# A change to a kernel

A Trainium2 kernel in raw Bass. Each change is traced through the code before it is run; then its result is given, and at the end why.

## The inputs

From the reference program:

~~~python
D_MODEL = 1024
BATCH = 1
SEQ = 512
DEPTH = 2
DEC_BATCH = 1
DEC_SEQ = 64
PAST_LEN = 256
CHUNK = 64
Q_BLOCK = 128
H_A = 8
HD_A = 64
W_A = H_A * HD_A
H_B = 8
HD_B = 64
W_B = H_B * HD_B
H_IDX = 8
D_IDX = 64
MAX_SELECT = 256
N_BUCKETS = 32
MAX_DISTANCE = 128
LN_EPS = 1e-5
ALPHA = (2 * DEPTH) ** 0.25
BETA = (8 * DEPTH) ** -0.25
SB_SCALE = HD_A ** -0.5
ATT_SCALE = HD_B ** -0.5
SPLIT_SIZES = (W_A, W_A, W_A, W_A, W_B, HD_B, HD_B, W_B, H_IDX * D_IDX, D_IDX, H_IDX, D_MODEL, D_MODEL)
D_IN = 4 * W_A + 2 * W_B + 2 * HD_B + H_IDX * D_IDX + D_IDX + H_IDX + 2 * D_MODEL
kernel_name = 'stickbreak_dsa_hybrid_stream_step'
_drawn_inputs = setup_inputs
def setup_inputs(seed: int = 0) -> dict:
    key = jax.random.key(seed)
    ks = jax.random.split(key, 18)
    nrm = jax.random.normal
    f32 = jnp.float32
    col_scale = jnp.concatenate([jnp.full((n,), s, f32) for n, s in zip(
        SPLIT_SIZES, (1.0, 1.0, BETA, 1.0, 1.0, 1.0, BETA, 1.0, 1.0, 1.0, 1.0, 1.0, 1.0))])
    return {
        'x_prompt': nrm(ks[0], (BATCH, SEQ, D_MODEL), f32),
        'x_sample': nrm(ks[1], (DEC_BATCH, DEC_SEQ, D_MODEL), f32),
        'cache_sb_k': nrm(ks[2], (DEPTH, DEC_BATCH, PAST_LEN, H_A, HD_A), f32),
        'cache_sb_v': BETA * nrm(ks[3], (DEPTH, DEC_BATCH, PAST_LEN, H_A, HD_A), f32),
        'cache_dsa_k': nrm(ks[4], (DEPTH, DEC_BATCH, PAST_LEN, HD_B), f32),
        'cache_dsa_v': BETA * nrm(ks[5], (DEPTH, DEC_BATCH, PAST_LEN, HD_B), f32),
        'cache_idx_k': nrm(ks[6], (DEPTH, DEC_BATCH, PAST_LEN, D_IDX), f32),
        'ln_in_g': 1.0 + 0.02 * nrm(ks[7], (D_MODEL,), f32),
        'ln_in_b': 0.02 * nrm(ks[8], (D_MODEL,), f32),
        'w_in': nrm(ks[9], (DEPTH, D_MODEL, D_IN), f32) * (D_MODEL ** -0.5) * col_scale,
        'b_in': 0.02 * nrm(ks[10], (DEPTH, D_IN), f32),
        'w_proj_a': nrm(ks[11], (DEPTH, W_A, D_MODEL), f32) * (W_A ** -0.5),
        'w_proj_b': nrm(ks[12], (DEPTH, W_B, D_MODEL), f32) * (W_B ** -0.5),
        'w_out': nrm(ks[13], (DEPTH, D_MODEL, D_MODEL), f32) * (D_MODEL ** -0.5) * BETA,
        'ln_g': 1.0 + 0.02 * nrm(ks[14], (DEPTH, D_MODEL), f32),
        'ln_b': 0.02 * nrm(ks[15], (DEPTH, D_MODEL), f32),
        'rel_bias': 0.2 * nrm(ks[16], (N_BUCKETS, H_B), f32),
    }
def setup_inputs(seed=0):
    import zlib
    import numpy as np
    out = dict(_drawn_inputs(seed))
    spreads = {}
    factors = {'cache_sb_k': 8.0,
     'cache_sb_v': 8.0,
     'cache_dsa_k': 5.506,
     'cache_dsa_v': 4.447,
     'cache_idx_k': 4.958,
     'ln_in_g': 2.79,
     'ln_in_b': 2.923,
     'w_proj_b': 3.886,
     'rel_bias': 8.0}
    for name, (base, spread) in spreads.items():
        noise = np.random.default_rng([zlib.crc32(name.encode()), seed]).standard_normal(out[name].shape)
        drawn = base * np.exp(spread * noise) if base else spread * noise
        out[name] = __import__('jax').numpy.asarray(drawn.astype(out[name].dtype))
    for name, factor in factors.items():
        out[name] = (out[name] * factor).astype(out[name].dtype)
    return out
~~~

## The kernel

This version passes the check below. Parts that the changes do not touch are left out, as marked.

~~~python
import numpy as np
import concourse.bass as bass
from concourse import mybir
from contextlib import ExitStack
D = 1024
DEPTH = 2
SEQ = 512
DEC = 64
PAST = 256
TOK = DEC + SEQ
KEYS = PAST + TOK
NH = 8
# ... lines 13 to 16 left out
ALPHA = (2 * DEPTH) ** 0.25
# ... lines 18 to 22 left out
HALF = TOK // 2
# ... lines 24 to 40 left out
UNITS = ([("KI", 0)] + [("QI", m) for m in range(4)] + [("KV", 0)]
# ... lines 42 to 45 left out
U = {x: n for n, x in enumerate(UNITS)}
N_WO = U[("WO", 0)]
N_G = U[("GB", 0)]
# ... lines 49 to 54 left out
assert NC % 2 == 0 and NU % 2 == 0
FIRST_UNIT = [sum(c[2] for c in CHUNKS[:n]) for n in range(NC + 1)]
DMAS = [2 if c[0] == "PR" else 1 for c in CHUNKS]
SLOT_DMAS = [sum(DMAS[n] for n in range(s, NC, 2)) for s in range(2)]
# ... lines 59 to 65 stand in the diff
NG = GROUP[-1] + 2
assert NG % 2 == 0
SUMS = ("A21+A22", "S1-A11", "A12-S2", "A11-A21")
# ... lines 69 to 75 stand in the diff
QUARTERS += [("WO", q, i) for q in range(4) for i in range(2)]
# ... lines 77 to 95 stand in the diff
def groups_through(u):
    return GROUP[u] + (2 if UNITS[u][0] == "PR" else 1)
def act_evacs(u):
    return sum(1 for k, _ in UNITS[:u] if k not in ("PR", "GA", "GB"))
N_EV = act_evacs(N_WO)
BIAS_COL = {"QA": 0, "KA": 4, "VA": 8, "GA": 12, "QB": 16, "KV": 20, "GB": 21, "QI": 25, "KI": 29, "RA": 30, "RB": 38}
NBIAS = 46
TILES = [(128 * i, 128) for i in range(4)] + [(SEQ, DEC)]
# ... lines 104 to 118 left out
    at = sum(128 * (j + 1) for j in range(i))
# ... lines 120 to 129 left out
A_UNITS = 8
Y_ORDER = [4, 5, 6, 7, 0, 1, 2, 3]
# ... lines 132 to 139 left out
def build(nc, A, outs):
# ... lines 141 to 147 left out
    with ctx:
        def sb(name, shape, dt):
            return ctx.enter_context(nc.sbuf_tensor(name, shape, dt))
        def sem(name):
            return ctx.enter_context(nc.semaphore(name))
# ... lines 153 to 158 left out
        xT_hi = sb("xT_hi", [128, K8, TOK], f32r)
# ... lines 160 to 163 left out
        qy = sb("qy", [128, 8, TOK], f32)
# ... lines 165 to 169 left out
        before = sb("before", [128, 640], bf16)
# ... lines 171 to 197 left out
        with ExitStack() as layout:
            layout.enter_context(nc.sbuf_tensor("below_keys", [128, PAIRS * SEQ + PAIRS * 2 * DEC + PAIRS * KEYS + 7 * W], f32))
            kb_hi, kb_lo, ki_hi, ki_lo = (layout.enter_context(nc.sbuf_tensor(n, [128, KEYS], f32r))
                                          for n in ("kb_hi", "kb_lo", "ki_hi", "ki_lo"))
        with ExitStack() as layout:
            wo_hi = layout.enter_context(nc.sbuf_tensor("wo_hi", [128, 4, 1024], f32r))
# ... lines 204 to 211 stand in the diff
            n = int(np.prod(shape))
            assert at + n <= REGION, (at, n)
            v = attn[:, at:at + n]
            if len(shape) == 2:
# ... lines 216 to 253 left out
        ps = ctx.enter_context(nc.psum_tensor("ps", [128, 8, 512], f32))
# ... lines 255 to 287 left out
        s_grp = sem("dense_group_done")
        s_ev = sem("dense_evacuated")
# ... lines 290 to 338 left out
        s_ylo_v = sem("last_y_low_parts_by_vector")
        s_ylo = sem("y_lo_ready")
        s_mul = sem("merge_step")
        s_mhi = sem("merged_hi_ready")
        s_mlo = sem("merged_lo_ready")
        s_qhi_w = sem("weight_quarter_hi_ready")
        s_qlo_w = sem("weight_quarter_lo_ready")
        s_qdone = sem("weight_quarter_used")
        s_whi = sem("second_w_out_hi_ready")
        s_wlo = sem("second_w_out_lo_ready")
        s_wsum = sem("weight_sums_ready")
        s_tf = sem("token_sum_steps")
        s_th = sem("token_sum_hi_ready")
        s_st = sem("block_products_combined")
# ... lines 353 to 358 stand in the diff
        s_spare = sem("sqrt_table_loaded")
        s_rstd = sem("rstd_ready")
        s_scaled = sem("x_times_g")
# ... lines 362 to 387 left out
        def unit_views(u):
            kind, _ = UNITS[u]
            c = CHUNK_OF[u]
            at = u - FIRST_UNIT[c]
            k8 = raw[c % 2][:, :].rearrange("p (k c) -> p k c", k=8)
            if kind == "WO":
                src = raw[c % 2][:, :].rearrange("p (k c) -> p k c", k=4)[:, 2 * at:2 * at + 2, :]
                j, q = divmod(u - N_WO, 4)
                dst = [(y[:, q, :] if j else x[(q + 1) % 2][:, :]).rearrange("p (k c) -> p k c", k=2)
                       for x, y in ((w_hi, wo_hi), (w_lo, wo_lo))]
            else:
                cols = HD + NH if kind == "KI" else 128
                src = k8[:, :, 128 * at:128 * at + cols]
                dst = [x[u % 2][:, :].rearrange("p (k c) -> p k c", k=8)[:, :, 0:cols] for x in (w_hi, w_lo)]
            return src, dst[0], dst[1]
        t3 = stage[:, :, :].rearrange("p a n -> p (a n)")[:, 0:4 * HALF].rearrange("p (k n) -> p k n", k=4)
        t24 = x_nat[:, :, :].rearrange("p a n -> p (a n)")[:, 12 * HALF:16 * HALF].rearrange("p (k n) -> p k n", k=4)
# ... lines 405 to 410 left out
        def quarter_views(Q):
            kind, n, i = QUARTERS[Q]
            cols = slice(512 * (Q % 2), 512 * (Q % 2) + 512)
            hi, lo = (x[Q % 4 // 2][:, cols] for x in (w_hi, w_lo))
# ... lines 415 to 417 left out
            hi, lo = (x.rearrange("p (k c) -> p k c", k=4) for x in (hi, lo))
# ... lines 419 to 424 left out
        def sig_slot(kind, m):
            return (4 if (m // 2) % 2 else 0) + (2 if kind == "RB" else 0) + m % 2
        def y_row(i):
            return 4 + i if i < 4 else i - 4
        def y_head(act, L, i):
            if i == Y_ORDER[0]:
                act.wait_ge(s_va_st, L * 32 + 32)
            act.wait_ge(s_gate, L * 8 + Y_ORDER.index(i) + 1)
# ... lines 433 to 503 left out
        def _(pe):
            mm = nc.tensor.matmul
# ... lines 506 to 531 left out
            def x_transpose(L, t):
                t0, n = TILES[t]
                for kk in range(2):
# ... lines 535 to 538 left out
                    elif L:
                        pe.wait_ge(s_res, (L - 1) * 10 + i + 1)
# ... lines 541 to 545 left out
            for L in range(DEPTH):
                def wait_evacuated(g):
                    if g >= 2:
                        u = max(n for n in range(T0) if GROUP[n] <= g - 2)
                        if UNITS[u][0] == "PR":
                            pe.wait_ge(s_mul, L * 16 + 2 * UNITS[u][1] + g - 2 - GROUP[u] + 1)
                        else:
                            pe.wait_ge(s_ev, L * N_EV + act_evacs(u) + (UNITS[u][0] not in ("GA", "GB")))
                def product(g, stationary, moving, rows_out, bank=None):
                    n = len(stationary)
                    for half in range(2):
                        out = ps[0:rows_out, (2 * (g % 2) if bank is None else bank) + half, 0:HALF]
                        for k in range(n):
                            (ah, al), (bh, bl) = stationary[k], moving[k]
                            for i, (a, b) in enumerate(((ah, bh), (ah, bl), (al, bh))):
                                last = mm(out, a, b[:, HALF * half:HALF * (half + 1)],
                                          start=(k == 0 and i == 0), stop=(k == n - 1 and i == 2))
                    last.then_inc(s_grp, 1)
                def dense(u):
                    kind, m = UNITS[u]
                    pe.wait_ge(s_lo, L * T0 + u + 2)
                    _, hi, lo = unit_views(u)
                    st = [(hi[:, k, :], lo[:, k, :]) for k in range(8)]
                    if kind == "PR":
# ... lines 570 to 581 stand in the diff
                            for i, (a, b) in enumerate(((hi, xT_hi), (hi, xT_lo), (lo, xT_hi))):
                                last = mm(out, a[:, k, :], b[:, k, QI_AT:TOK], start=(k == 0 and i == 0),
                                          stop=(k == 7 and i == 2))
                        last.then_inc(s_grp, 1)
                        return
                    mv = [(xT_hi[:, k, :], xT_lo[:, k, :]) for k in range(8)]
                    product(GROUP[u], st, mv, HD + NH if kind == "KI" else 128)
                def front(u, half):
                    if half == 0:
                        pe.wait_ge(s_lo, L * T0 + u + 2)
# ... lines 592 to 594 left out
                    if L:
                        pe.wait_ge(s_res, L * 10 - (2 if u == 0 else 0))
                    _, hi, lo = unit_views(u)
# ... lines 598 to 605 left out
                    if half:
                        last.then_inc(s_grp, 1)
# ... lines 608 to 622 left out
                pe.wait_ge(s_ev, L * N_EV + 1)
# ... lines 624 to 658 left out
                def dense_with_scores(u, s):
# ... lines 660 to 662 left out
                    _, hi, lo = unit_views(u)
# ... lines 664 to 744 left out
                def qa_group(n, ks):
# ... lines 746 to 755 left out
                    _, hi, lo = unit_views(u)
# ... lines 757 to 781 left out
                def stick_transpose(p):
# ... lines 783 to 789 left out
                    for hh in range(2):
                        for i, at, nk in A_TILES[c]:
                            for b in range(i + 1):
                                src = (256 if c == 2 else 512) * hh + at + 128 * b
                                bank, dst = (2, src) if c == 2 else (2 + hh, at + 128 * b)
# ... lines 795 to 825 left out
                def dense_half(n):
                    u = N_G + n // 2
                    if n % 2 == 0:
                        pe.wait_ge(s_lo, L * T0 + u + 2)
# ... lines 830 to 833 left out
                    _, hi, lo = unit_views(u)
# ... lines 835 to 839 left out
                    last.then_inc(s_grp if n % 2 else s_gd, 1)
                pe.wait_ge(s_ev, L * N_EV + act_evacs(N_QA))
# ... lines 842 to 869 left out
                stick_values(NP - 1)
                for u in range(N_G + A_UNITS, T0):
                    dense(u)
# ... lines 873 to 879 stand in the diff
                        pe.wait_ge(s_mul, L * 16 + 2 * n + i // 2 + 1)
                    elif i == 0:
                        pe.wait_ge(s_c11, L * N_PAIR + pair_of(kind, n) + 1)
                    else:
                        pe.wait_ge(s_st, L * 7 * N_PAIR + 7 * pair_of(kind, n) + (0, 2, 6, 4, 5, 7)[i])
                first, second = slice(0, 4), slice(4, 8)
# ... lines 886 to 890 left out
                def quarter_product(Q, out, moving, go_on=False):
                    pe.wait_ge(s_qlo_w, L * NQ + Q + 1)
                    _, hi, lo = quarter_views(Q)
                    bh, bl = moving
                    for k in range(4):
                        for i, (a, b) in enumerate(((hi, bh), (hi, bl), (lo, bh))):
                            last = mm(out, a[:, k, :], b[:, k, :], start=(k == 0 and i == 0 and not go_on),
                                      stop=(k == 3 and i == 2), skip_group_check=True)
                    return last
                def pair_products(kind, J):
                    for i in range(7):
                        if i == 2:
# ... lines 903 to 911 stand in the diff
                def merge_products(m):
                    for i in range(2):
                        for half in range(2):
                            cols = slice(HALF * half, HALF * half + HALF)
                            bank_free("PR", m, 2 * i + half)
# ... lines 917 to 923 stand in the diff
                    merge_products(2 * J + 1)
                def out_products(u, t, bank, first, last_k):
# ... lines 926 to 931 stand in the diff
                                      start=(first and k == 0 and i == 0), stop=(last_k and k == 1 and i == 2),
                                      skip_group_check=True)
                        if t == 4 and u < N_WO + 3:
                            last.then_inc(s_qdone, 1)
                    return last
                for q in range(4):
                    pe.wait_ge(s_qlo_w, L * NQ + Q_WO + 2 * q + 2)
                    pe.wait_ge(s_mlo, L * 8 + 2 * q + 2)
                    for t in range(5):
                        if q == 0 and t % 2 == 0:
                            pe.wait_ge(s_mul, L * 16 + 13 + t // 2)
                        last = out_products(N_WO + q, t, (4, 5, 6, 7, 0)[t], q == 0, q == 3)
                        if q == 3:
                            last.then_inc(s_wo, 1)
                for t in range(5):
                    if t < 2:
                        pe.wait_ge(s_mul, L * 16 + 16)
                    elif t >= 3:
                        pe.wait_ge(s_res, L * 10 + 3 + t)
# ... lines 951 to 958 left out
        def _(act):
            act_f = nc.scalar.activation
            def head_of(L, u):
# ... lines 962 to 967 left out
                elif u < T0:
                    act.wait_ge(s_grp, L * NG + groups_through(u - 2))
                else:
                    act.wait_ge(s_qdone, L * N_USED + Q_WO)
                src, hi, _ = unit_views(u)
                act_f(hi, src, ACT.Copy).then_inc(s_hi if u < T0 else s_whi, 1)
# ... lines 974 to 1048 left out
            for L in range(DEPTH):
                def head(u):
                    head_of(L, u)
                def evacuate(u):
# ... lines 1053 to 1057 left out
                    bank = 2 * (g % 2)
# ... lines 1059 to 1157 left out
                def token_major(j):
# ... lines 1159 to 1161 left out
                    if kind == "KV":
                        dst = kv_nat[:, 0:5, :]
                    elif kind == "KA":
                        dst = stage[:, m % 2, :].rearrange("p (t n) -> p t n", t=5)
# ... lines 1166 to 1169 left out
                    else:
                        if m == 0:
                            act.wait_ge(s_acc, L * NH * N_IDX + NH * N_IDX)
                        dst = v_a[:, 0:5, 128 * m:128 * m + 128]
# ... lines 1174 to 1267 left out
                def quarter_head(Q):
                    kind, n, i = QUARTERS[Q]
                    c = CHUNK_OF[U[(kind, 2 * n if kind in ("RA", "RB") else n)]]
                    if i == 0 and (kind in ("RA", "RB") or n % 2 == 0):
                        act.wait_ge(s_arr[c % 2], L * 16 * SLOT_DMAS[c % 2] + 16 * arrived_at(c))
                    if kind in ("RA", "RB") and ST_LEFT[i][0] == "S":
                        made = (1, 2, 4, 3)[int(ST_LEFT[i][1]) - 1]
                        act.wait_ge(s_wsum, L * 4 * N_PAIR + 4 * pair_of(kind, n) + made)
                    if Q < 4:
                        act.wait_ge(s_grp, L * NG + groups_through(T0 - 2 + Q // 2))
                    else:
                        act.wait_ge(s_qdone, L * N_USED + Q - 3)
                    src, hi, _ = quarter_views(Q)
                    act_f(hi, src, ACT.Copy).then_inc(s_qhi_w, 1)
                def token_sum_hi(dst, src, made):
                    act.wait_ge(s_tf, L * 14 + made)
                    act_f(dst, src, ACT.Copy).then_inc(s_th, 1)
                def merged_hi(m):
                    act.wait_ge(s_pr, L * 8 + m + 1)
                    act_f(late_m_hi[:, m, :], qy[:, sig_slot("RA", m), :], ACT.Copy).then_inc(s_mhi, 1)
                def pair_sigmoids(kind, J, next_quarters):
                    P = pair_of(kind, J)
                    q0 = L * N_USED + QAT[(kind, J, 0)]
                    slot = [qy[:, sig_slot(kind, 2 * J + n), :] for n in range(2)]
# ... lines 1292 to 1302 stand in the diff
                        quarter_head(next_quarters[i])
                        if i == 4:
                            act.wait_ge(s_st, L * 7 * N_PAIR + 7 * P + 4)
                            act_f(slot[0][:, HALF:TOK], slot[0][:, HALF:TOK], ACT.Sigmoid,
                                  bias=bias[:, col[0]:col[0] + 1]).then_inc(s_ev, 1)
                    act.wait_ge(s_st, L * 7 * N_PAIR + 7 * P + 7)
                    act_f(slot[1], slot[1], ACT.Sigmoid, bias=bias[:, col[1]:col[1] + 1]).then_inc(s_ev, 1)
                for n, u in enumerate(range(N_G + A_UNITS, N_G + A_UNITS + 3)):
                    evacuate(u)
# ... lines 1312 to 1331 stand in the diff
                    for m in (2 * J, 2 * J + 1):
                        q = QAT[("PR", m, 0)]
                        quarter_head(q + 4)
                        quarter_head(q + 5)
                        merged_hi(m)
# ... lines 1337 to 1344 left out
        def _(dve):
# ... lines 1346 to 1350 left out
            v.memset(x_nat[DEC:128, 4, :], 0.0).then_inc(s_const_b, 1)
            def layer_norm(L, t):
# ... lines 1353 to 1357 left out
                v.scalar_tensor_tensor(row, row, mean_var[:, t, 0:1], gb[:, 0, :], ALU.subtract,
                                       ALU.mult).then_inc(s_scaled, 1)
# ... lines 1360 to 1363 left out
                for half, signal in ((slice(0, 512), s_x0), (slice(512, D), s_x)):
                    v.scalar_tensor_tensor(x_nat[:, t, half], x_nat[:, t, half], rstd[:, t:t + 1], gb[:, 1, half],
                                           ALU.mult, ALU.add).then_inc(signal, 1)
            def x_rest(L, t):
                t0, n = TILES[t]
                for kk in range(2):
# ... lines 1370 to 1372 left out
                    v.tensor_tensor(xT_lo[:, 4 * kk:4 * kk + 4, t0:t0 + n],
                                    ps[:, 4 + i % 4, 0:4 * n].rearrange("p (k n) -> p k n", k=4), hi,
                                    ALU.subtract).then_inc(s_xlo, 1)
# ... lines 1376 to 1388 left out
            def first_x_rest(i):
                dve.wait_ge(s_xhi, i + 1)
                src, hi = first_views(i)
                if i < 8:
                    pair, b = divmod(i, 4)
                    lo = xT_lo[:, 2 * b:2 * b + 2, 256 * pair:256 * pair + 256]
                else:
                    lo = xT_lo[:, 4 * (i - 8):4 * (i - 8) + 4, SEQ:TOK]
# ... lines 1397 to 1407 left out
            def first_rest(u):
                dve.wait_ge(s_hi, u + 1)
                src, hi, lo = unit_views(u)
# ... lines 1411 to 1435 left out
            for L in range(DEPTH):
# ... lines 1437 to 1562 left out
                def mask_z(p):
# ... lines 1564 to 1572 left out
                    def both(a):
# ... lines 1574 to 1595 left out
                def gate_half(n):
# ... lines 1597 to 1599 left out
                    if n % 2:
                        dve.wait_ge(s_grp, L * NG + groups_through(N_G + n // 2))
# ... lines 1602 to 1606 left out
                    v.tensor_scalar(gate[:, i, HALF * (n % 2):HALF * (n % 2) + HALF], ps[:, 4 + n % 2, 0:HALF],
                                    bias[:, col:col + 1], None, ALU.add).then_inc(s_gh, 1)
                def ya_out(m):
                    dve.wait_ge(s_av, L * NP + A_CHUNKS * m + A_CHUNKS)
                    v.tensor_copy(qy[:, 4 + m, SEQ:TOK], ps[:, 7, 0:DEC]).then_inc(s_ya, 1)
                    v.tensor_copy(qy[:, 4 + m, 0:SEQ], ps[:, 6, :]).then_inc(s_ya, 1)
                b11, b12 = ([x[:, 0:4, HALF * n:HALF * n + HALF].bitcast(f32) for x in (xT_hi, xT_lo)] for n in range(2))
                b21, b22 = ([x[:, 4:8, HALF * n:HALF * n + HALF].bitcast(f32) for x in (xT_hi, xT_lo)] for n in range(2))
                def token_sum_step(n, out, in0, in1, op):
                    dve.wait_ge(s_tf, L * 14 + n)
                    v.tensor_tensor(out, in0, in1, op).then_inc(s_tf, 1)
                def token_sum_early(n):
                    if n == 0:
                        dve.wait_ge(s_ki_st, L * 32 + 32)
                        dve.wait_ge(s_kv_st, L * 64 + 64)
                        token_sum_step(0, t1[:, :, :], b12[0], b11[0], ALU.subtract)
                    elif n == 1:
                        token_sum_step(1, t1[:, :, :], t1[:, :, :], b12[1], ALU.add)
                    elif n == 2:
                        token_sum_step(2, t1[:, :, :], t1[:, :, :], b11[1], ALU.subtract)
                    elif n == 3:
                        for slot in range(2):
                            dve.wait_ge(s_ka_st[slot], L * 64 + 64)
                        token_sum_step(3, t3, b22[0], b12[0], ALU.subtract)
                    elif n == 4:
                        token_sum_step(4, t3, t3, b22[1], ALU.add)
                    elif n == 5:
                        token_sum_step(5, t3, t3, b12[1], ALU.subtract)
                def token_sums_late():
                    token_sum_step(6, t24, b22[0], t1[:, :, :], ALU.subtract)
                    token_sum_step(7, t24, t24, b22[1], ALU.add)
                    dve.wait_ge(s_th, L * 4 + 1)
                    token_sum_step(8, t1_lo[:, :, :], t1[:, :, :], t1_hi[:, :, :].bitcast(f32), ALU.subtract)
                    dve.wait_ge(s_th, L * 4 + 2)
                    token_sum_step(9, t3_lo[:, :, :], t3, t3_hi[:, :, :].bitcast(f32), ALU.subtract)
# ... lines 1642 to 1647 stand in the diff
                def weight_sums(kind, J, steps):
                    P = pair_of(kind, J)
                    c = CHUNK_OF[U[(kind, 2 * J)]]
                    a11, a12, a21, a22 = (weight_block(J, kind, n) for n in ("A11", "A12", "A21", "A22"))
                    s1, s2, s3, s4 = (weight_sum(n) for n in range(4))
                    done = L * 4 * N_PAIR + 4 * P
                    if 0 in steps:
                        dve.wait_ge(s_arr[c % 2], L * 16 * SLOT_DMAS[c % 2] + 16 * arrived_at(c))
                        if P:
                            dve.wait_ge(s_qlo_w, L * NQ + quarter_of_pair(P - 1) + 4)
                        v.tensor_tensor(s1, a21, a22, ALU.add).then_inc(s_wsum, 1)
                        dve.wait_ge(s_wsum, done + 1)
                        v.tensor_tensor(s2, s1, a11, ALU.subtract).then_inc(s_wsum, 1)
                    if 1 in steps:
                        if P:
                            dve.wait_ge(s_qlo_w, L * NQ + quarter_of_pair(P - 1) + 6)
                        dve.wait_ge(s_wsum, done + 2)
                        v.tensor_tensor(s4, a12, s2, ALU.subtract).then_inc(s_wsum, 1)
                        v.tensor_tensor(s3, a11, a21, ALU.subtract).then_inc(s_wsum, 1)
                def combine(kind, J, steps):
                    P = pair_of(kind, J)
                    at = L * 7 * N_PAIR + 7 * P
                    q0 = L * N_USED + QAT[(kind, J, 0)]
                    one, two = (qy[:, sig_slot(kind, 2 * J + n), :] for n in range(2))
                    acc, c22, c12 = two[:, 0:HALF], two[:, HALF:TOK], one[:, HALF:TOK]
# ... lines 1673 to 1683 stand in the diff
                        dve.wait_ge(s_st, at + 1)
                        v.tensor_tensor(acc, acc, bank(1), ALU.add).then_inc(s_st, 1)
                    if 1 in steps:
                        dve.wait_ge(s_qdone, q0 + 4)
                        dve.wait_ge(s_st, at + 2)
                        v.tensor_tensor(c12, acc, bank(3), ALU.add).then_inc(s_st, 1)
                        dve.wait_ge(s_qdone, q0 + 5)
                        dve.wait_ge(s_st, at + 3)
                        v.tensor_tensor(c12, c12, bank(4), ALU.add).then_inc(s_st, 1)
                    if 2 in steps:
                        dve.wait_ge(s_qdone, q0 + 6)
                        v.tensor_tensor(acc, acc, bank(5), ALU.add).then_inc(s_st, 1)
                        dve.wait_ge(s_st, at + 5)
                        v.tensor_tensor(c22, acc, bank(3), ALU.add).then_inc(s_st, 1)
                        dve.wait_ge(s_qdone, q0 + 7)
                        v.tensor_tensor(acc, acc, bank(6), ALU.add).then_inc(s_st, 1)
# ... lines 1700 to 1724 left out
                gate_half(0)
                sum_later(1)
                for p in range(A_LAG, NP + A_LAG + 1):
                    if p < NP:
# ... lines 1729 to 1736 stand in the diff
                        sum_later(p - 1)
                dve.wait_ge(s_ya, L * 2 * PAIRS + 2 * PAIRS)
                for n, i in enumerate(Y_ORDER):
# ... lines 1740 to 1753 stand in the diff
                    for t in range(5):
                        row = x_nat[:, t, :]
                        v.tensor_tensor(row, row, gain_in, ALU.mult).then_inc(s_x_in, 1)
                    for t in range(5):
                        row = x_nat[:, t, :]
                        dve.wait_ge(s_x_in, t + 1)
                        v.tensor_tensor(row, row, shift_in, ALU.add).then_inc(s_x_in, 1)
                    dve.wait_ge(s_x_in, 10)
                def merge(m):
# ... lines 1763 to 1771 stand in the diff
                        sg = qy[:, sig_slot(kind, m), :].rearrange("p (a n) -> p a n", a=2)
                        v.tensor_tensor(sg, sg, ps[:, bank:bank + 2, 0:HALF], ALU.mult).then_inc(s_mul, 1)
# ... lines 1774 to 1785 stand in the diff
                    weight_sums("RB", J, (1,))
                    combine("RA", J, (2,))
                    combine("RB", J, (0, 1, 2))
                    merge(2 * J)
# ... lines 1790 to 1794 left out
                dve.wait_ge(s_back, L * 16 + 16)
                def residual(j, t):
                    nt = TILES[t][1]
                    n = 5 * j + t
# ... lines 1799 to 1805 stand in the diff
                    residual(0, t)
                dve.wait_ge(s_gb, L * 32 + 32)
                for t in range(6):
# ... lines 1809 to 1814 left out
        def _(pool):
            g = nc.gpsimd
            pool.sem_inc(s_lo, 1)
            for L in range(DEPTH):
                def rest(u):
                    pool.wait_ge(s_hi, L * T0 + u + 1)
                    src, hi, lo = unit_views(u)
                    half = lo.shape[1] // 2
                    g.tensor_tensor(lo[:, 0:half, :], src[:, 0:half, :], hi[:, 0:half, :].bitcast(f32), ALU.subtract)
                    g.tensor_tensor(lo[:, half:, :], src[:, half:, :], hi[:, half:, :].bitcast(f32),
                                    ALU.subtract).then_inc(s_lo, 1)
                if L:
                    rest(0)
                pool.wait_ge(s_lo, L * T0 + 2)
# ... lines 1829 to 1842 left out
                def softmax_query_lo(u):
                    m = UNITS[u][1]
                    pool.wait_ge(s_qhi, L * 8 + 4 + m + 1)
                    g.tensor_tensor(q_lo[:, m, :], qy[:, 4 + m, :], q_hi[:, m, :].bitcast(f32), ALU.subtract).then_inc(s_qblo, 1)
# ... lines 1847 to 1870 left out
                def masked_bias(s):
# ... lines 1872 to 1886 left out
                    g.tensor_tensor(mb[:, far:nk], mask[0:n, mk + far:mk + nk], bn, ALU.add).then_inc(s_mb, 1)
# ... lines 1888 to 1903 left out
                def log_weight(p):
# ... lines 1905 to 1907 left out
                    g.tensor_tensor(z, z, sp_slot[p % 3][:, 0:w], ALU.subtract).then_inc(s_lw, 1)
                rest(N_QA + 5)
                for p in range(NP):
                    log_weight(p)
                    for n in HALVES_AT.get(p + 1, []):
                        if n % 2:
                            rest(N_G + 2 + n // 2)
                for n in range(6, A_UNITS):
                    rest(N_G + 2 + n)
                def y_rest(i):
# ... lines 1918 to 1943 stand in the diff
                    for m in (2 * J, 2 * J + 1):
                        q = QAT[("PR", m, 0)]
                        if L == 0 and m == 6:
                            pool.wait_ge(s_qdone, q)
# ... lines 1948 to 1952 left out
                pool.wait_ge(s_mlo, L * 8 + 8)
# ... lines 1954 to 1957 left out
                for u in range(N_WO + 4, NU):
                    pool.wait_ge(s_whi, L * 4 + u - N_WO - 3)
                    src, hi, lo = unit_views(u)
                    g.tensor_tensor(lo[:, 0, :], src[:, 0, :], hi[:, 0, :].bitcast(f32), ALU.subtract)
                    g.tensor_tensor(lo[:, 1, :], src[:, 1, :], hi[:, 1, :].bitcast(f32), ALU.subtract).then_inc(s_wlo, 1)
# ... lines 1963 to 2002 left out
~~~

## The check

Each version is built for the chip and then run in the instruction-level simulator with its race detector on. The run must end, and the outputs must be finite and agree with the reference within bounds. A version can fail by a data race, a semaphore race, a deadlock, NaN or inf, wrong values, a read of memory that it has not written, or a refusal by the build. The simulator fills memory that was never written with NaN and refuses most reads of bytes that still belong to an earlier tile.

## Change 1, to the kernel above

~~~diff
--- before.py
+++ after.py
@@ -59,7 +59,8 @@
 CHUNK_OF = [n for n, c in enumerate(CHUNKS) for _ in range(c[2])]
 def arrived_at(c):
     return sum(DMAS[n] for n in range(c % 2, c + 1, 2))
-T0 = U[("RA", 2)]
+J0 = 2
+T0 = U[("RA", 2 * J0)]
 GROUP = []
 for _k, _m in UNITS[:T0]:
     GROUP.append(GROUP[-1] + (2 if UNITS[len(GROUP) - 1][0] == "PR" else 1) if GROUP else 0)
@@ -69,7 +70,7 @@
 ST_LEFT = ("A11", "S2", "A12", "S1", "S4", "S3", "A22")
 ST_BANK = (0, 1, 0, 2, 3, 4, 5)
 QUARTERS = []
-for _J in range(1, 4):
+for _J in range(J0, 4):
     QUARTERS += [(k, _J, i) for k in ("RA", "RB") for i in range(7)]
     QUARTERS += [("PR", m, i) for m in (2 * _J, 2 * _J + 1) for i in range(2)]
 Q_WO = len(QUARTERS)
@@ -77,19 +78,19 @@
 NQ = len(QUARTERS)
 N_USED = NQ - 2
 QAT = {x: n for n, x in enumerate(QUARTERS)}
-N_PAIR = 6
-TOKEN_SUM_AT = {13: (0,), 14: (1, 2), 15: (3,)}
+N_PAIR = 2 * (4 - J0)
+PR_BANK = (0, 4, 4, 0)
 def pair_of(kind, J):
-    return 2 * (J - 1) + (kind == "RB")
+    return 2 * (J - J0) + (kind == "RB")
 def quarter_of_pair(P):
-    return QAT[(("RA", "RB")[P % 2], P // 2 + 1, 0)]
+    return QAT[(("RA", "RB")[P % 2], P // 2 + J0, 0)]
 BANK_USES = []
-for _J in range(1, 4):
+for _J in range(J0, 4):
     BANK_USES += [(k, _J, i) for k in ("RA", "RB") for i in range(6)]
     BANK_USES += [("PR", m, 2 * i + h) for m in (2 * _J, 2 * _J + 1) for i in range(2) for h in range(2)]
 BANK_AT = {x: n for n, x in enumerate(BANK_USES)}
 def tail_bank(kind, n, i):
-    return BANK_AT[(kind, n, i)] % 8
+    return (BANK_AT[(kind, n, i)] + 4) % 8
 def quarters_through(c):
     kind, n, _ = CHUNKS[c]
     return QAT[(kind, n, 6)] + 1 if kind in ("RA", "RB") else QAT[(kind, 2 * n + 1, 1)] + 1
@@ -204,8 +205,10 @@
             wo_lo = layout.enter_context(nc.sbuf_tensor("wo_lo", [128, 4, 1024], f32r))
         late_y_hi = sb("late_y_hi", [128, 8, TOK], f32r)
         late_y_lo = sb("late_y_lo", [128, 8, TOK], f32r)
-        late_m_hi = sb("late_m_hi", [128, 8, TOK], f32r)
-        late_m_lo = sb("late_m_lo", [128, 8, TOK], f32r)
+        late_m = sb("late_m", [128, 8, 2 * TOK], f32r)
+        late_m_hi = late_m[:, :, 0:TOK]
+        late_m_both = late_m[:, :, SEQ:TOK + DEC]
+        late_m_lo = late_m[:, :, TOK + DEC:2 * TOK]
         t2_hi = sb("t2_hi", [128, 4, HALF], f32r)
         sb("above_late", [128, REGION - 4 * 8 * TOK - 4 * HALF], f32)
         def view(at, *shape):
@@ -353,6 +356,7 @@
         s_c11 = sem("first_block_out_of_psum")
         s_wo = sem("w_out_tile_done")
         s_res = sem("residual_added")
+        s_res_hi = sem("sample_residual_high_parts_added")
         s_bnst = sem("bn_stats_ready")
         s_mv = sem("mean_var_ready")
         s_std = sem("std_ready")
@@ -570,12 +574,19 @@
                         for i in range(2):
                             if m == 0:
                                 wait_evacuated(GROUP[u] + i)
+                            elif m == 2:
+                                pe.wait_ge(s_mul, L * 16 + 3 + i)
+                            elif m == 3:
+                                pe.wait_ge(s_ev, L * N_EV + act_evacs(U[("RB", 2 + i)]) + 1)
                             pe.wait_ge(s_ylo, L * 6 + 6)
                             pe.wait_ge(s_ylo_v, L * 2 + 2)
                             mv = [(late_y_hi[:, 4 * i + k, :], late_y_lo[:, 4 * i + k, :]) for k in range(4)]
-                            product(GROUP[u] + i, st[4 * i:4 * i + 4], mv, 128, 4 * m + 2 * i)
+                            product(GROUP[u] + i, st[4 * i:4 * i + 4], mv, 128, PR_BANK[m] + 2 * i)
                         return
-                    wait_evacuated(GROUP[u])
+                    if kind == "RA" and m >= 2:
+                        pe.wait_ge(s_mul, L * 16 + m - 1)
+                    else:
+                        wait_evacuated(GROUP[u])
                     if kind == "QI":
                         out = ps[:, 2 * (GROUP[u] % 2), 0:TOK - QI_AT]
                         for k in range(8):
@@ -873,7 +884,7 @@
                 def bank_free(kind, n, i):
                     at = BANK_AT[(kind, n, i)]
                     if at < 8:
-                        pe.wait_ge(s_mul, L * 16 + at // 2 + 1)
+                        pe.wait_ge(s_mul, L * 16 + 4 * J0 - 4 + at // 2 + 1)
                         return
                     kind, n, i = BANK_USES[at - 8]
                     if kind == "PR":
@@ -903,9 +914,9 @@
                             pe.wait_ge(s_st, L * 7 * N_PAIR + 7 * pair_of(kind, J) + 1)
                         else:
                             bank_free(kind, J, ST_BANK[i])
-                        if J == 1 and kind == "RA" and i == 1:
+                        if J == J0 and kind == "RA" and i == 1:
                             pe.wait_ge(s_tf, L * 14 + 11)
-                        if J == 1 and kind == "RA" and i == 6:
+                        if J == J0 and kind == "RA" and i == 6:
                             pe.wait_ge(s_tf, L * 14 + 14)
                         quarter_product(QAT[(kind, J, i)], ps[:, tail_bank(kind, J, ST_BANK[i]), 0:HALF], ST_RIGHT[i],
                                         i == 2).then_inc(s_qdone, 1)
@@ -917,7 +928,7 @@
                             last = quarter_product(QAT[("PR", m, i)], ps[:, tail_bank("PR", m, 2 * i + half), 0:HALF],
                                                    (late_y_hi[:, 4 * i:4 * i + 4, cols], late_y_lo[:, 4 * i:4 * i + 4, cols]))
                         last.then_inc(s_qdone, 1)
-                for J in range(1, 4):
+                for J in range(J0, 4):
                     pair_products("RA", J)
                     pair_products("RB", J)
                     merge_products(2 * J)
@@ -926,6 +937,14 @@
                     t0, nt = TILES[t]
                     _, hi, lo = unit_views(u)
                     q = (u - N_WO) % 4
+                    if t == 4:
+                        for k in range(2):
+                            both = late_m_both[:, 2 * q + k, :]
+                            for i, b in enumerate((hi, lo)):
+                                last = mm(ps[:, bank, :], both, b[:, k, :],
+                                          start=(first and k == 0 and i == 0), stop=(last_k and k == 1 and i == 1),
+                                          skip_group_check=True)
+                        return last
                     for k in range(2):
                         for i, (a, b) in enumerate(((late_m_hi, hi), (late_m_hi, lo), (late_m_lo, hi))):
                             last = mm(ps[0:nt, bank, :], a[:, 2 * q + k, t0:t0 + nt], b[:, k, :],
@@ -1292,11 +1311,7 @@
                     col = [BIAS_COL[kind] + 2 * J + n for n in range(2)]
                     for i in range(7):
                         if i == 2:
-                            if J == 1:
-                                act.wait_ge(s_ylo, L * 6 + 6)
-                                act.wait_ge(s_ylo_v, L * 2 + 2)
-                            else:
-                                act.wait_ge(s_mlo, L * 8 + 2 * J - 2)
+                            act.wait_ge(s_mlo, L * 8 + 2 * J - 2)
                             act.wait_ge(s_qdone, q0 + 3)
                             act_f(slot[0][:, 0:HALF], ps[:, tail_bank(kind, J, 0), 0:HALF], ACT.Sigmoid,
                                   bias=bias[:, col[0]:col[0] + 1]).then_inc(s_c11, 1)
@@ -1312,20 +1327,27 @@
                     head(u + 2)
                     y_head(act, L, Y_ORDER[2 * n + 2])
                     y_head(act, L, Y_ORDER[2 * n + 3])
-                    if n == 1:
+                for u in range(N_G + A_UNITS + 3, T0):
+                    kind, m = UNITS[u]
+                    if kind != "PR":
+                        evacuate(u)
+                    if u + 2 < T0:
+                        head(u + 2)
+                    else:
+                        quarter_head(2 * (m % 2))
+                        quarter_head(2 * (m % 2) + 1)
+                    if kind == "PR":
+                        merged_hi(m)
+                    if (kind, m) == ("RA", 2):
                         act.wait_ge(s_gate, L * 8 + 8)
                         token_sum_hi(t1_hi[:, :, :], t1[:, :, :], 3)
+                    if (kind, m) == ("RA", 3):
                         token_sum_hi(t3_hi[:, :, :], t3, 6)
+                    if (kind, m) == ("RB", 2):
                         token_sum_hi(t2_hi[:, :, :], t24, 8)
-                evacuate(T0 - 3)
-                head(T0 - 1)
-                act.wait_ge(s_grp, L * NG + groups_through(T0 - 3))
-                token_sum_hi(xT_hi[:, 0:4, HALF:TOK], t24, 13)
-                for m in range(2):
-                    quarter_head(2 * m)
-                    quarter_head(2 * m + 1)
-                    merged_hi(m)
-                for J in range(1, 4):
+                    if (kind, m) == ("RB", 3):
+                        token_sum_hi(xT_hi[:, 0:4, HALF:TOK], t24, 13)
+                for J in range(J0, 4):
                     q = QAT[("RA", J, 0)]
                     pair_sigmoids("RA", J, range(q + 4, q + 11))
                     pair_sigmoids("RB", J, range(q + 11, q + 18))
@@ -1642,6 +1664,7 @@
                     dve.wait_ge(s_th, L * 4 + 3)
                     token_sum_step(10, t2_lo[:, :, :], t24, t2_hi[:, :, :].bitcast(f32), ALU.subtract)
                     token_sum_step(11, t24, b21[0], t24, ALU.subtract)
+                    token_sum_step(12, t24, t24, b21[1], ALU.add)
                 def last_token_sum_lo():
                     dve.wait_ge(s_th, L * 4 + 4)
                     token_sum_step(13, t4_lo[:, :, :], t24, b12[0], ALU.subtract)
@@ -1673,11 +1696,7 @@
                     def bank(i):
                         return ps[:, tail_bank(kind, J, ST_BANK[i]), 0:HALF]
                     if 0 in steps:
-                        if J == 1:
-                            dve.wait_ge(s_ylo, L * 6 + 6)
-                            dve.wait_ge(s_ylo_v, L * 2 + 2)
-                        else:
-                            dve.wait_ge(s_mlo, L * 8 + 2 * J - 2)
+                        dve.wait_ge(s_mlo, L * 8 + 2 * J - 2)
                         dve.wait_ge(s_qdone, q0 + 1)
                         v.tensor_copy(acc, bank(0)).then_inc(s_st, 1)
                         dve.wait_ge(s_qdone, q0 + 2)
@@ -1729,8 +1748,6 @@
                         mask_z(p)
                     for n in HALVES_AT[p - 1]:
                         gate_half(n)
-                        for step in TOKEN_SUM_AT.get(n, ()):
-                            token_sum_early(step)
                     if p > A_LAG and (p - A_LAG) % A_CHUNKS == 0:
                         ya_out((p - A_LAG) // A_CHUNKS - 1)
                     if p <= NP:
@@ -1740,14 +1757,12 @@
                     dve.wait_ge(s_silu, L * A_UNITS + n + 1)
                     y = qy[:, y_row(i), :]
                     v.tensor_tensor(y, y, gate[:, i, :], ALU.mult).then_inc(s_gate, 1)
-                token_sum_early(4)
-                token_sum_early(5)
-                token_sums_late()
+                for n in range(3):
+                    token_sum_early(n)
                 for n, i in enumerate(Y_ORDER[6:]):
                     dve.wait_ge(s_yhi, L * 8 + 7 + n)
                     v.tensor_tensor(late_y_lo[:, i, :], qy[:, y_row(i), :], late_y_hi[:, i, :].bitcast(f32),
                                     ALU.subtract).then_inc(s_ylo_v, 1)
-                token_sum_step(12, t24, t24, b21[1], ALU.add)
                 def scale_and_shift_x():
                     dve.wait_ge(s_back, 16)
                     dve.wait_ge(s_gb_in, 32)
@@ -1763,9 +1778,9 @@
                     u = U[("PR", m)]
                     dve.wait_ge(s_ev, L * N_EV + act_evacs(u))
                     for i, kind in enumerate(("RA", "RB")):
-                        if m < 2:
+                        if u < T0:
                             dve.wait_ge(s_grp, L * NG + GROUP[u] + i + 1)
-                            bank = 4 * m + 2 * i
+                            bank = PR_BANK[m] + 2 * i
                         else:
                             dve.wait_ge(s_qdone, L * N_USED + QAT[("PR", m, i)] + 1)
                             bank = tail_bank("PR", m, 2 * i)
@@ -1774,12 +1789,18 @@
                     dve.wait_ge(s_mul, L * 16 + 2 * m + 2)
                     a, b = qy[:, sig_slot("RA", m), :], qy[:, sig_slot("RB", m), :]
                     v.tensor_tensor(a, a, b, ALU.add).then_inc(s_pr, 1)
-                weight_sums("RA", 1, (0,))
+                token_sum_early(3)
                 merge(0)
-                weight_sums("RA", 1, (1,))
+                token_sum_early(4)
+                merge(1)
+                token_sum_early(5)
+                token_sums_late()
+                weight_sums("RA", J0, (0,))
+                merge(2)
+                weight_sums("RA", J0, (1,))
                 last_token_sum_lo()
-                merge(1)
-                for J in range(1, 4):
+                merge(3)
+                for J in range(J0, 4):
                     combine("RA", J, (0,))
                     weight_sums("RB", J, (0,))
                     combine("RA", J, (1,))
@@ -1799,7 +1820,13 @@
                     dve.wait_ge(s_wo, L * 10 + n + 1)
                     xs = x_nat[0:nt, t, 512 * j:512 * j + 512]
                     bank = ((4, 5, 6, 7, 0), (1, 2, 3, 1, 2))[j][t]
-                    v.scalar_tensor_tensor(xs, xs, ALPHA, ps[0:nt, bank, :], ALU.mult, ALU.add).then_inc(s_res, 1)
+                    if t < 4:
+                        v.scalar_tensor_tensor(xs, xs, ALPHA, ps[:, bank, :], ALU.mult, ALU.add).then_inc(s_res, 1)
+                    else:
+                        v.scalar_tensor_tensor(xs, xs, ALPHA, ps[0:nt, bank, :], ALU.mult,
+                                               ALU.add).then_inc(s_res_hi, 1)
+                        dve.wait_ge(s_res_hi, L * 2 + j + 1)
+                        v.tensor_tensor(xs, xs, ps[nt:2 * nt, bank, :], ALU.add).then_inc(s_res, 1)
                     dve.wait_ge(s_res, L * 10 + n + 1)
                     v.bn_stats(stats[:, t, 6 * j:6 * j + 6], x_nat[:, t, 512 * j:512 * j + 512]).then_inc(s_bnst, 1)
                 for t in range(5):
@@ -1918,26 +1945,31 @@
                     pool.wait_ge(s_yhi, L * 8 + Y_ORDER.index(i) + 1)
                     g.tensor_tensor(late_y_lo[:, i, :], qy[:, y_row(i), :], late_y_hi[:, i, :].bitcast(f32),
                                     ALU.subtract).then_inc(s_ylo, 1)
-                for n in range(4):
-                    if n < 3:
-                        y_rest(Y_ORDER[2 * n])
-                        y_rest(Y_ORDER[2 * n + 1])
-                    if n < 3:
-                        rest(N_G + A_UNITS + 2 + n)
+                for n in range(3):
+                    y_rest(Y_ORDER[2 * n])
+                    y_rest(Y_ORDER[2 * n + 1])
+                    rest(N_G + A_UNITS + 2 + n)
                 def quarter_rest(Q):
                     pool.wait_ge(s_qhi_w, L * NQ + Q + 1)
                     src, hi, lo = quarter_views(Q)
                     g.tensor_tensor(lo, src, hi.bitcast(f32), ALU.subtract).then_inc(s_qlo_w, 1)
                 def merged_rest(m):
                     pool.wait_ge(s_mhi, L * 8 + m + 1)
-                    g.tensor_tensor(late_m_lo[:, m, :], qy[:, sig_slot("RA", m), :],
-                                    late_m_hi[:, m, :].bitcast(f32), ALU.subtract).then_inc(s_mlo, 1)
-                rest(T0 - 1)
-                for m in range(2):
-                    quarter_rest(2 * m)
-                    quarter_rest(2 * m + 1)
-                    merged_rest(m)
-                for J in range(1, 4):
+                    merged = qy[:, sig_slot("RA", m), :]
+                    g.tensor_tensor(late_m_lo[:, m, :], merged[:, 0:SEQ],
+                                    late_m_hi[:, m, 0:SEQ].bitcast(f32), ALU.subtract)
+                    g.tensor_tensor(late_m_both[:, m, DEC:2 * DEC], merged[:, SEQ:TOK],
+                                    late_m_hi[:, m, SEQ:TOK].bitcast(f32), ALU.subtract).then_inc(s_mlo, 1)
+                for u in range(N_G + A_UNITS + 3, T0):
+                    kind, m = UNITS[u]
+                    if u + 2 < T0:
+                        rest(u + 2)
+                    else:
+                        quarter_rest(2 * (m % 2))
+                        quarter_rest(2 * (m % 2) + 1)
+                    if kind == "PR":
+                        merged_rest(m)
+                for J in range(J0, 4):
                     q = QAT[("RA", J, 0)]
                     for Q in range(q + 4, q + 18):
                         quarter_rest(Q)
~~~

### Trace

1. Hunks in order.
- `J0 = 2`, `T0 = U[("RA", 4)]`: unit pairs 0 and 1 are dense, pairs 2 and 3 use block products. `QUARTERS`, `N_PAIR`, `BANK_USES`, `tail_bank` (+4) and `PR_BANK` follow.
- `late_m_hi/lo` become slices of one `late_m`, with `late_m_both` at columns 512:640.
- New semaphore `s_res_hi`.
- PE `dense`: new bank waits for PR 2, PR 3, RA 2, RA 3; `bank_free` offset; token sum waits moved to `J0`.
- PE `out_products`: a separate branch for `t == 4`.
- Act: `pair_sigmoids` wait simplified; the unit loop now runs to T0.
- DVE: token sums and merges reordered; `combine` wait simplified; `residual` split for t = 4.
- Pool: loops match Act; `merged_rest` is in two parts.

2. Sizes. `late_m` is 8*2*576 floats per partition, equal to the two former tensors, so `REGION - 4 * 8 * TOK` still holds. The slices are hi 0:576, both 512:640, lo 640:1152 (512 wide). Sample hi is both[0:64] and sample lo is both[64:128], at columns 576:640. `merged_rest` writes lo 0:512 and both[64:128]; Act writes hi 0:576. Every byte that `out_products` reads is written, and `s_mlo` is attached to the second Pool write. The first Pool write carries no increment of its own. Both work elementwise on the same partitions, core by core, and completion of the second on all cores follows each core's own first share. Closed as far as the skill's Pool description goes.

3. Dense banks. By the order of the Act loop and the PR entries, take RA0 at group g: RA0, RA1, RB0, RB1 are g..g+3, PR0 g+4,5, PR1 g+6,7, RA2 g+8, RA3 g+9, RB2 g+10, RB3 g+11, PR2 g+12,13, PR3 g+14,15. NG = g+16 is asserted even, so g is even. The exact unit list is left out. PR0 uses banks 0..3, PR1 4..7. RA2 uses 0,1 after `s_mul` 1, the product that read banks 0,1. RA3 uses 2,3 after 2. RB2 waits for the evacuation of RA2, RB3 for that of RA3. PR2 uses 4..7 after `s_mul` 3 and 4, the readers of PR1. PR3 uses 0,1 after RB2's evacuation and 2,3 after RB3's. No collision here.

4. Tail banks. Use 0 is bank 4 and waits `s_mul` 5 (merge(2), banks 4,5); use 2 waits 6; use 4 is bank 0 and waits 7, PR3's first product; use 6 waits 8. There are 40 uses; the last eight (32..39) lie in banks 4..7, 0..3, so `s_mul` 13 + t//2 in the output loop still names the right readers. Closed.

5. Could Act overwrite y in `qy` when it evacuates RA2 (slot 4) before `late_y_lo` was made? RA2's group follows PR0 on PE, which waited `s_ylo` 6 and `s_ylo_v` 2. The evacuation needs RA2's group, so order holds through PE. For J = 2, slots 0 to 3 wait `s_mlo` 2, after merged_rest(1). Closed.

6. Token sums. Act waits `s_tf` 3 after RA2, 6 after RA3, 8 after RB2, 13 after RB3. DVE runs step 3, merge(0), 4, merge(1), 5, then 6 to 12, needing `s_th` 1, 2, 3. Merge(0) and merge(1) need only PR0 and PR1, which PE has issued. Step 12 raises `s_tf` to 13, and step 13 waits `s_th` 4, which Act gives at RB3. Act overwrites xT_hi[:, 0:4, HALF:] only after evacuating RB3, the last dense reader. No cycle.

7. Residual. The t = 4 output is [128, 512]: rows 0:64 hold m_hi times (hi + lo), rows 64:128 m_lo times (hi + lo). The two DVE instructions add both, the second waiting `s_res_hi` L*2+j+1. Its PSUM input starts at partition 64 and its SBUF input at 0; the skill's quadrant hang concerns two SBUF inputs. Values are right, legality closes.

8. `out_products`, increments. After the edit, the `t == 4` branch issues its matmuls and ends in `return last`. The old lines `if t == 4 and u < N_WO + 3: last.then_inc(s_qdone, 1)` sit below it inside the ordinary `for k` loop. Can they still fire? They require t == 4, and every t == 4 call has returned already. They are dead. The new branch has no `then_inc`, and callers add only `s_wo` when q == 3.

9. What was the count? The increment stood inside `for k in range(2)`, for units N_WO..N_WO+2: 3*2 = 6 per layer. `N_USED = NQ - 2` and NQ = Q_WO + 8, so N_USED = Q_WO + 6: the books still expect those six. With J0 = 2, Q_WO = 2*(14+4) = 36, NQ = 44, N_USED = 42. After the change, `s_qdone` reaches 7 per pair times 4 plus 2 per PR unit times 4 = 28 + 8 = 36 in layer 0, and stops.

10. Who waits above 36? `quarter_head(Q)` waits `s_qdone >= L * N_USED + Q - 3` for Q >= 4. In the printed loop, m = 7 has q = 34 and heads 38 and 39, waiting 35 and 36: met. Quarters 40..43 are headed in left out lines; through this function, Q = 40 waits 37, which needs the removed increment. PE for q = 2 waits `s_qlo_w >= Q_WO + 6 = 42`, and Pool's `quarter_rest(40)` waits for `s_qhi_w` 41. So PE waits for Pool, Pool for Act, Act for `s_qdone` 37, and nobody raises it.

11. Does the finding depend on the left out calls? Even if those four were made otherwise, layer 1 would meet the shortage. `quarter_head(4)` at L = 1 waits 42 + 1 = 43. PE can run layer 1 quarters 0 to 3 at most, since quarter 4 needs `s_qlo_w` 44 + 5, so the count reaches at most 40. `head_of` for the second w_out units also waits `s_qdone >= L * N_USED + Q_WO`, which is 36 in layer 0 and 78 in layer 1. In each case the wait cannot be met.

12. Could a race come first? The steps before the output products closed: banks, qy slots, xT_hi reuse. The missing increment only makes waits stricter, so it does not release a buffer early.

13. Weighing. The rearranged banks and token sums hold together in the visible lines. The certain fault is the early return that skips the six `s_qdone` increments per layer. The forecast is a hang in layer 0, with PE at `s_qlo_w` for q = 2 and Act at `s_qdone` 37, on every schedule.

Verdict before the run: it deadlocks (chance of passing: 3 in 100).

### Result

The version failed with a data race.

~~~text
RaceCondition: Single-core race (core 0)
READ(w_hi1) without proper synchronization with prior op WRITE(w_hi1) which is Activation instruction #410, but this READ is only synchronized with Activation instructions through #408.
Prior Instruction I-9006 : ACT Activation wait:S[weight_quarter_used]>=35 out=[dt.float32r@w_hi1_set:[[1024, 128], [1, 512]]] in=[dt.float32@raw0_set+1024:[[2048, 128], [1, 512]], 0, 1, 0] func=ActivationFunctionType.Copy  update:S[weight_quarter_hi_ready]++1
Current Instruction I-3920 :  PE Matmult wait:S[merge_step]>=13 out=[dt.float32@ps_set+2048:[[4096, 128], [1, 512]]] in=[dt.float32r@w_hi1_set:[[1024, 128], [1, 512]], dt.float32r@late_m_set:[[9216, 128], [1, 128]]] start_tensor_calc=True stop_tensor_calc=False tile_size=(128, 128) tile_position=(0, 0) 
  Fil
~~~

## Trying a fix

PE's product at `S[merge_step]>=13`, for unit `N_WO`, reads `w_hi1`; Act #410 writes that tile's first half and waits for `S[weight_quarter_used]>=35`. By `Q - 3`, #410 is quarter 38, while PE waited only for `Q_WO + 2`, quarters 36 and 37. The rest of the message is cut. `J0 = 2` cut `Q_WO` from 54 to 36, so `Q % 4 // 2` now puts the first w_out quarters in tile 0, but `unit_views` keeps `(q + 1) % 2`. The tile must follow `Q_WO`; changing `quarter_views` would upset the reuse waits. Step 8's lost `s_qdone` increments are a separate fault behind this one: the `t == 4` branch must raise it after each `k`.

~~~diff
--- before.py
+++ after.py
@@ -398,5 +398,5 @@
                 src = raw[c % 2][:, :].rearrange("p (k c) -> p k c", k=4)[:, 2 * at:2 * at + 2, :]
                 j, q = divmod(u - N_WO, 4)
-                dst = [(y[:, q, :] if j else x[(q + 1) % 2][:, :]).rearrange("p (k c) -> p k c", k=2)
+                dst = [(y[:, q, :] if j else x[(Q_WO // 2 + q) % 2][:, :]).rearrange("p (k c) -> p k c", k=2)
                        for x, y in ((w_hi, wo_hi), (w_lo, wo_lo))]
             else:
@@ -945,4 +945,6 @@
                                           start=(first and k == 0 and i == 0), stop=(last_k and k == 1 and i == 1),
                                           skip_group_check=True)
+                            if u < N_WO + 3:
+                                last.then_inc(s_qdone, 1)
                         return last
                     for k in range(2):
@@ -951,6 +953,4 @@
                                       start=(first and k == 0 and i == 0), stop=(last_k and k == 1 and i == 2),
                                       skip_group_check=True)
-                        if t == 4 and u < N_WO + 3:
-                            last.then_inc(s_qdone, 1)
                     return last
                 for q in range(4):
~~~

Units `N_WO` to `N_WO + 3` now read tiles 0, 1, 0, 1, where their quarters lie, and `s_qdone` gains six per layer, reaching `N_USED` = 42. Each increment follows the last read of its quarter. The risk is layer 1: tile 1 is now the last one read, and the waits of its first heads are left out. The head of unit 0 likely already waits for the fourth unit, and unit 1 follows it on Act. No space changes. Chance of passing: 73 in 100.

The patched version passed the check.

The run passes: the slot formula and the six increments together suffice, though neither hunk was run alone and the patched version was not run on a chip. The patch cures both faults and gives up no part of the change. `Q_WO // 2` also keeps the slots right for another `J0`, while `Q_WO` stays even. The forecast guessed at the left-out waits of layer 1's first heads; the pass agrees with it without showing those lines.

## Why change 1 failed

The rule comes from the code: `out_products` must read the buffer that the quarter writers filled. Before the change `Q_WO` was 54, so quarters 54 and 55 went to index 1, and the fixed `+ 1` sent q = 0 there too.

The second rule is also the code's: `N_USED = NQ - 2` counts six increments of `s_qdone` by the w_out units, so the last reader of each of those quarters, t = 4, has to give them. Before the change the `t == 4` test inside the ordinary `k` loop did.

A chip would compute wrong values at this point. Whatever the timing, q = 0 reads old PR quarters 34 and 35, w_out quarters 38 and 39, or a mix of them, and never its own 36 and 37.

The trace in hindsight. Step 12 went wrong. It said that the earlier steps "closed: banks, qy slots, xT_hi reuse", but no step had compared the weight buffers `w_hi` and `w_lo`. Step 9 had computed `Q_WO` = 36 and used it only for counts. Setting `(q + 1) % 2` beside `Q % 4 // 2` with 54 and then 36 would have shown the mismatch before the run.

The fault of steps 8 to 11 is real in the code. Step 11's closing "In each case the wait cannot be met" is false for `head_of` in layer 0: that wait is for 36, and step 9's own count reaches 36. It holds for layer 1. The hang did not show in the run, since the q = 0 read is met first, so step 13's forecast of how the version fails was false. The patched version has `if u < N_WO + 3:` inside the `k` loop of the t = 4 branch, which gives back the 3*2 = 6 increments.

To carry over. When a change alters how many items precede a stage in a rotating buffer, evaluate the writer's and the reader's slot formulas with the old and the new count. A fixed offset such as `+ 1` can encode the old phase of the rotation: 54 and 36 quarters are both even, but at two quarters to a tile they are 27 and 18 fills, one odd and one even. When a new branch returns early, check which increments it skips.
